# A change to a kernel

A Trainium2 kernel in Tile for eight cores. Each change is traced through the code before it is run; then its result is given, and at the end why.

## The inputs

From the reference program:

~~~python
D_MODEL = 1024
BATCH = 1
SEQ = 2048
DEPTH = 1
N_HEADS = 16
N_KV_HEADS = 4
HEAD_DIM = 64
ATTN_WIDTH = N_HEADS * HEAD_DIM
KV_WIDTH = N_KV_HEADS * HEAD_DIM
WINDOW = 128
BLOCK = 128
REL_BUCKETS = 32
REL_MAX_DIST = 128
NEG_INF = -1e30
HYENA_WIDTH = 1024
HYENA_ORDER = 2
SHORT_CONV = 3
FILTER_EMB = 33
FILTER_HIDDEN = 64
DECAY_FAST = 0.3
DECAY_SLOW = 1.5
DECAY_TARGET = 1e-2
N_BRANCHES = 2
SPLIT_SIZES = (ATTN_WIDTH, KV_WIDTH, KV_WIDTH, ATTN_WIDTH,
               (HYENA_ORDER + 1) * HYENA_WIDTH, HYENA_WIDTH, N_BRANCHES * D_MODEL)
IN_COLS = ATTN_WIDTH + 2 * KV_WIDTH + ATTN_WIDTH + (HYENA_ORDER + 1) * HYENA_WIDTH + HYENA_WIDTH + N_BRANCHES * D_MODEL
DEEPNORM_ALPHA = (2 * DEPTH) ** 0.25
DEEPNORM_BETA = (8 * DEPTH) ** -0.25
LN_EPS = 1e-5
kernel_name = "hybrid_swa_hyena_deepnorm_encoder"
_drawn_inputs = setup_float32
def setup_float32(seed: int = 0) -> dict:
    key = jax.random.key(0)
    ks = jax.random.split(key, 24)
    f32 = jnp.float32
    nrm = lambda k, shape, sc: jax.random.normal(k, shape, f32) * sc
    L_ = DEPTH
    C3 = (HYENA_ORDER + 1) * HYENA_WIDTH
    return {
        "x": nrm(ks[0], (BATCH, SEQ, D_MODEL), 1.0),
        "w_in": nrm(ks[1], (L_, D_MODEL, IN_COLS), D_MODEL ** -0.5),
        "rel_bias": nrm(ks[2], (REL_BUCKETS, N_HEADS), 0.5),
        "attn_sink": nrm(ks[3], (L_, N_HEADS), 0.5),
        "conv_w": nrm(ks[4], (L_, SHORT_CONV, C3), SHORT_CONV ** -0.5),
        "conv_b": nrm(ks[5], (L_, C3), 0.01),
        "filt_w1": nrm(ks[6], (L_, FILTER_EMB, FILTER_HIDDEN), FILTER_EMB ** -0.5),
        "filt_b1": nrm(ks[7], (L_, FILTER_HIDDEN), 0.1),
        "filt_w2": nrm(ks[8], (L_, FILTER_HIDDEN, FILTER_HIDDEN), FILTER_HIDDEN ** -0.5),
        "filt_b2": nrm(ks[9], (L_, FILTER_HIDDEN), 0.1),
        "filt_w3": nrm(ks[10], (L_, FILTER_HIDDEN, FILTER_HIDDEN), FILTER_HIDDEN ** -0.5),
        "filt_b3": nrm(ks[11], (L_, FILTER_HIDDEN), 0.1),
        "filt_w4": nrm(ks[12], (L_, FILTER_HIDDEN, 2 * HYENA_WIDTH), 0.05 * FILTER_HIDDEN ** -0.5),
        "filt_freq": 1.0 + nrm(ks[13], (L_, FILTER_HIDDEN), 0.05),
        "hyena_skip": nrm(ks[14], (L_, HYENA_WIDTH), 1.0),
        "w_branch_attn": nrm(ks[15], (L_, ATTN_WIDTH, D_MODEL), DEEPNORM_BETA * ATTN_WIDTH ** -0.5),
        "w_branch_hyena": nrm(ks[16], (L_, HYENA_WIDTH, D_MODEL), DEEPNORM_BETA * HYENA_WIDTH ** -0.5),
        "w_out": nrm(ks[17], (L_, D_MODEL, D_MODEL), DEEPNORM_BETA * D_MODEL ** -0.5),
        "ln_g": 1.0 + nrm(ks[18], (L_, D_MODEL), 0.01),
        "ln_b": nrm(ks[19], (L_, D_MODEL), 0.01),
    }
def setup_float32(seed=0):
    import zlib
    import numpy as np
    out = dict(_drawn_inputs(seed))
    spreads = {}
    factors = {'rel_bias': 8.0,
     'attn_sink': 8.0,
     'conv_b': 31.504,
     'filt_b1': 8.0,
     'filt_b2': 7.515,
     'filt_b3': 7.564,
     'filt_freq': 8.0,
     'w_branch_attn': 4.906,
     'ln_g': 33.704,
     'ln_b': 32.981}
    for name, (base, spread) in spreads.items():
        noise = np.random.default_rng([zlib.crc32(name.encode()), seed]).standard_normal(out[name].shape)
        drawn = base * np.exp(spread * noise) if base else spread * noise
        out[name] = __import__('jax').numpy.asarray(drawn.astype(out[name].dtype))
    for name, factor in factors.items():
        out[name] = (out[name] * factor).astype(out[name].dtype)
    return out
def setup_inputs():
    return {k: jnp.asarray(v).astype(jnp.bfloat16) for k, v in setup_float32(0).items()}
~~~

## The kernel

This version passes the check below.

~~~python
import math
import ml_dtypes
import numpy as np
import concourse.bass as bass
from concourse import mybir
BF = mybir.dt.bfloat16
F32 = mybir.dt.float32
AF = mybir.ActivationFunctionType
ALU = mybir.AluOpType
AX = mybir.AxisListType
bf16 = ml_dtypes.bfloat16
RG = [list(range(8))]
SEQ = 2048
ALPHA = 2.0 ** 0.25
NEG = -1e30
ROUND = 1.5 * 2.0 ** 23
def input_shard_spec():
    return {"x": (None, ("core_a", "core_b", "hbm"), None)}
def _t5_bucket(rel):
    half, max_exact = 16, 8
    ret = (rel > 0).astype(np.int32) * half
    n = np.abs(rel)
    n_safe = np.maximum(n, 1).astype(np.float32)
    large = max_exact + (np.log(n_safe / max_exact) / math.log(128 / max_exact) * (half - max_exact)).astype(np.int32)
    large = np.minimum(large, half - 1)
    return (ret + np.where(n < max_exact, n, large)).astype(np.int32)
def _constants():
    fl = np.arange(512)
    fo = np.stack([fl.reshape(4, 128), 1023 - fl.reshape(4, 128)], 1).reshape(-1)
    wof = lambda f: 2 * np.pi * (f + 0.5) / 4096
    sof = lambda f: (-1.0) ** f
    te = np.concatenate([4 * np.arange(256), 4 * np.arange(256) + 2])
    to = 2 * np.arange(512) + 1
    we, wo, se_, so_ = wof(fl), wof(fo), sof(fl), sof(fo)
    ce = np.cos(np.outer(te, we))
    ce[0] *= 0.5
    se = se_ * np.sin(np.outer(te, we))
    co = np.cos(np.outer(to, wo))
    so = so_ * np.sin(np.outer(to, wo))
    c1 = np.cos(1024 * we)
    se[0] = c1
    fte = np.stack([ce, se]).reshape(2, 4, 128, 512).transpose(2, 1, 0, 3).reshape(128, 4096)
    fto = np.stack([co, so]).reshape(2, 4, 128, 1024).transpose(2, 1, 0, 3).reshape(128, 8192)
    ft = np.concatenate([fte, fto], 1)
    ite = np.stack([np.cos(np.outer(we, te)), se_[:, None] * np.sin(np.outer(we, te))]) / 2048.0
    ito = np.stack([np.cos(np.outer(wo, to)), so_[:, None] * np.sin(np.outer(wo, to))]) / 2048.0
    ite = ite.reshape(2, 4, 128, 512).transpose(2, 1, 0, 3).reshape(128, 4096)
    ito = ito.reshape(2, 8, 128, 512).transpose(2, 1, 0, 3).reshape(128, 8192)
    it = np.concatenate([ite, ito], 1)
    c1col = np.stack([c1.reshape(4, 128).T, -c1.reshape(4, 128).T], 1).reshape(128, 8) / 2048.0
    rows = c1[None]
    tl = np.stack([np.stack([te, 2048 - te]), np.stack([to, 2048 - to])])
    tl[0, 1, 0] = 1024
    tl = tl.reshape(-1)
    f32 = np.float32
    bands = 16
    t = np.linspace(0.0, 1.0, SEQ, dtype=f32)[:, None]
    wv = (f32(2.0 * math.pi) * np.arange(SEQ, dtype=f32)[:, None] / f32(SEQ)).astype(f32)
    fb = np.linspace(1e-4, bands - 1, bands, dtype=f32)[None, :]
    ph = (fb * wv).astype(f32).astype(np.float64)
    z = np.concatenate([t, np.cos(ph).astype(f32), -np.sin(ph).astype(f32)], -1)
    feat = z[tl].T.reshape(33, 8, 256).transpose(1, 0, 2)
    max_decay = math.log(1e-2) / 0.3
    min_decay = math.log(1e-2) / 1.5
    deltas = np.abs(np.linspace(min_decay, max_decay, 1024, dtype=f32))
    dec = np.exp(-t.astype(np.float64) * deltas[None].astype(np.float64))
    d = dec[tl].reshape(2, 2, 4, 128, 1024).copy()
    d[0, 0, 0, 0] *= 2.0
    d[0, 1, 0, 0] = dec[1024]
    d = d.reshape(16, 128, 8, 128).transpose(2, 1, 0, 3)
    eye = np.eye(128)
    sel = np.zeros((128, 128))
    sel[np.arange(128) % 64, np.arange(128)] = 1.0
    ids = np.concatenate([eye, eye, -eye, eye[::-1], sel], 1)
    rel = np.arange(512) - 255
    oh = np.zeros((33, 512))
    valid = np.abs(rel) <= 128
    b = _t5_bucket(rel)
    oh[b[valid], np.arange(512)[valid]] = 1.0
    oh[32, ~valid] = NEG
    c = lambda a, dt=bf16: np.ascontiguousarray(a.astype(dt))
    return dict(ft=c(ft), it=c(it), c1col=c(c1col), rows=c(rows), feat=c(feat, f32), dec=c(d), ids=c(ids), oh=c(oh))
def kernel(tc, ins, outs):
    nc = tc.nc
    out = outs[0]
    cn = {k: nc.inline_tensor(v, name="hk_" + k) for k, v in _constants().items()}
    bvec = nc.dram_tensor("hk_bvec", [2, 512], BF)
    x = ins["x"][0]
    w_in = ins["w_in"][0].rearrange("(k p) c -> p k c", p=128)
    gpid = nc.gpsimd.partition_id()
    ds = bass.ds
    sdma, gdma, adma = nc.sync.dma_start, nc.gpsimd.dma_start, nc.scalar.dma_start
    with tc.sbuf_pool(name="big", bufs=1) as big, tc.sbuf_pool(name="cst", bufs=1) as cst, \
            tc.sbuf_pool(name="t4", bufs=8) as t4p, tc.sbuf_pool(name="wk", bufs=2) as wk, \
            tc.psum_pool(name="pmm", bufs=2) as pmm, tc.psum_pool(name="ptr", bufs=1) as ptr, \
            tc.psum_pool(name="psc", bufs=2) as psc, tc.psum_pool(name="pft", bufs=2) as pft, \
            tc.psum_pool(name="ppv", bufs=1) as ppv:
        def t4(name, shape=(128, SEQ), dt=BF):
            return t4p.tile(list(shape), dt, name=name, tag="t4")
        KB = 1024
        oA, oB, oC, oD, oE, oG, oM = 0, 32 * KB, 56 * KB, 80 * KB, 94 * KB, 110 * KB, 118 * KB
        epos = [oC]
        def early(name, shape, dt):
            nb = int(np.prod(shape[1:])) * (4 if dt == F32 else 2)
            t = big.tile(list(shape), dt, name=name, offset=epos[0])
            epos[0] += (nb + 31) // 32 * 32
            assert epos[0] <= oD
            return t
        xT = big.tile([128, 8, 4, 8, 64], BF, name="xT", offset=oA)
        ft = big.tile([128, 12288], BF, name="ftab", offset=oB)
        fte = ft[:, 0:4096].rearrange("p (b j s f) -> p b j s f", b=2, j=2, s=2)
        fto = ft[:, 4096:].rearrange("p (j s i a f) -> p j s i a f", j=4, s=2, i=4, a=2)
        wA = big.tile([128, 7, 8, 128], BF, name="wA", offset=oD)
        gates = big.tile([128, 16, 256], BF, name="gates", offset=oG)
        mg = big.tile([128, 8, 256], BF, name="mg", offset=oM)
        xmine = cst.tile([128, 4, 8, 64], BF, name="xmine")
        xs = [big.tile([128, 1024], BF, name=f"xs{j}", offset=oE + 8 * KB + 2 * KB * j) for j in range(2)]
        GB = {0: 4608, 1: 3584, 2: 2560, 3: 5632, 4: 0, 6: 1536}
        def load_w(g):
            if g == 5:
                half = (pid // 2) * 64
                sdma(out=wA[:, 5, :, 0:64], in_=w_in[:, :, ds(1024 + half, 64)])
                sdma(out=wA[:, 5, :, 64:128], in_=w_in[:, :, ds(1280 + half, 64)])
            else:
                sdma(out=wA[:, g, :, :], in_=w_in[:, :, ds(GB[g] + pid * 128, 128)])
        wb = {}
        def load_wb(d2):
            wb[d2] = big.tile([128, 8, 256], BF, name=f"wb{d2}", offset=oE + 4 * KB * (d2 % 4))
            c = 6656 + 256 * d2
            sdma(out=wb[d2][:], in_=w_in[:, :, c:c + 256])
        ids = cst.tile([128, 640], BF, name="ids")
        ident = ids[:, 0:128]
        adma(out=ident, in_=cn["ids"][:, 0:128])
        for j in range(2):
            sdma(out=xs[j][:], in_=x[128 * j:128 * j + 128, :])
        pid = nc.sync.partition_id()
        warm = cst.tile([1, 8], F32, name="warm")
        nc.vector.memset(warm[:], 0.0)
        nc.scalar.activation(warm[:], warm[:], AF.Silu)
        load_w(0)
        load_w(1)
        mrow = early("mrow", [32, 128], BF)
        nc.vector.memset(mrow[:], 0.0)
        prow = early("prow", [32, 128], BF)
        nc.vector.memset(prow[:], 0.0)
        cw = ins["conv_w"][0].rearrange("j (g c) -> j g c", g=3)
        cb = ins["conv_b"].rearrange("a (g c) -> a g c", g=3)
        w1b = early("w1b", [33, 64], BF)
        adma(out=w1b[:], in_=ins["filt_w1"][0])
        for i, nm in enumerate(["filt_b1", "filt_b2", "filt_b3", "filt_freq"]):
            n = 2 if i >= 2 else 1
            adma(out=mrow[i:i + 1, 0:64 * n].rearrange("a (n c) -> a n c", n=n),
                 in_=ins[nm][:, :].unsqueeze(1).to_broadcast([1, n, 64]))
        feat = early("feat", [33, 256], F32)
        gdma(out=feat[:], in_=cn["feat"][ds(gpid, 1)].rearrange("a p f -> (a p) f"))
        w2b = early("w2b", [64, 64], BF)
        adma(out=w2b[:], in_=ins["filt_w2"][0])
        w3b = early("w3b", [64, 2, 64], BF)
        adma(out=w3b[:], in_=ins["filt_w3"][0].unsqueeze(1).to_broadcast([64, 2, 64]))
        for j in range(3):
            gdma(out=prow[3 * j:3 * j + 3, :], in_=cw[j, :, ds(gpid * 128, 128)])
        gdma(out=prow[9:12, :], in_=cb[0, :, ds(gpid * 128, 128)])
        rb = early("rb", [33, 2], BF)
        nc.vector.memset(rb[:], 1.0)
        gdma(out=rb[0:32, :], in_=ins["rel_bias"][:, ds(gpid * 2, 2)])
        oh = early("oh", [33, 512], BF)
        gdma(out=oh[:], in_=cn["oh"][:])
        def mm_psum(name):
            return pmm.tile([128, 512], F32, name=name, tag="mm")
        def ft_psum(name):
            return pft.tile([128, 512], F32, name=name, tag="ft")
        def gate_unit(d2):
            ps = mm_psum("gps")
            for a in range(2):
                for k in range(8):
                    nc.tensor.matmul(ps[:, 256 * a:256 * a + 256], wb[d2][:, k, 128 * a:128 * a + 128],
                                     xmine[:, :, k, :], start=(k == 0), stop=(k == 7))
            nc.scalar.activation(gates[:, 2 * d2:2 * d2 + 2, :].rearrange("p a b -> p (a b)"), ps[:], AF.Tanh, scale=0.5)
        with tc.manual_schedule(engines={mybir.EngineType.PE}):
            for j in range(2):
                tp = (ptr, psc)[j].tile([128, 8, 128], BF, name="xtp", tag=("tr", "sc")[j])
                for k in range(8):
                    nc.tensor.transpose(tp[:, k, :], xs[j][:, 128 * k:128 * k + 128], ident)
                for h in range(2):
                    (nc.vector.tensor_copy if h == 0 else nc.scalar.copy)(xmine[:, 2 * j + h], tp[:, :, 64 * h:64 * h + 64])
            nc.vector.tensor_copy(wA[:, 4, 0, 0:1], xmine[:, 3, 0, 0:1])
            with tc.collective(replica_groups=RG, shared_outs=[xT[:]], sems=4) as cc:
                incs = []
                for i in range(4):
                    incs.append(cc.remote_dma_broadcast_einops(xT[:, :, i], xmine[:, i], remote_sem=cc.sems[i],
                                                               repeat="R p k f -> S p R k f"))
                for i in range(4):
                    cc.wait_inc(cc.sems[i], incs[i], acquire=[xT[:, :, i]])
            for g in (4, 5):
                load_w(g)
            sink = cst.tile([128, 2], BF, name="sink")
            sdma(out=ids[:, 128:640], in_=cn["ids"][:, 128:640])
            sdma(out=sink[:], in_=ins["attn_sink"][0:1, ds(pid * 2, 2)].to_broadcast([128, 2]))
            w4 = early("w4", [128, 256], BF)
            w4d = ins["filt_w4"][0]
            sdma(out=w4[0:64, 0:128], in_=w4d[:, ds(pid * 128, 128)])
            sdma(out=w4[64:128, 0:128], in_=w4d[:, ds(1024 + pid * 128, 128)])
            skip = cst.tile([1, 128], BF, name="skip")
            sdma(out=skip[:], in_=ins["hyena_skip"][:, ds(pid * 128, 128)])
            load_w(6)
            rows = cst.tile([1, 512], BF, name="rows")
            sdma(out=rows[:], in_=cn["rows"][:])
            c1col = cst.tile([128, 8], BF, name="c1col")
            sdma(out=c1col[:], in_=cn["c1col"][:])
            dec = cst.tile([128, 16, 128], BF, name="dec", tag="dec")
            sdma(out=dec[:], in_=cn["dec"][ds(pid, 1)].rearrange("a p j c -> (a p) j c"))
            load_w(2)
            load_w(3)
            for q in range(6):
                sdma(out=ft[:, 2048 * q:2048 * q + 2048], in_=cn["ft"][:, 2048 * q:2048 * q + 2048])
            for d2 in range(4):
                load_wb(d2)
            def proj(g, q):
                ps = mm_psum("pj")
                for k in range(8):
                    nc.tensor.matmul(ps[:], wA[:, g, k, :], xT[:, 2 * q:2 * q + 2, :, k, :],
                                     start=(k == 0), stop=(k == 7))
                return ps
            par = cst.tile([128, 32], F32, name="par")
            mpar = cst.tile([128, 32], F32, name="mpar")
            def small_params(row, dst):
                pp = ptr.tile([128, 8, 128], BF, name="pp", tag="tr")
                nc.tensor.transpose(pp[:, 0, 0:32], row[:, :], ids[0:32, 0:32])
                nc.vector.tensor_copy(dst[:], pp[:, 0, 0:32])
            conv_in = {}
            def conv_u(g):
                u = early("u", [128, SEQ + 2], BF) if g < 2 else t4("u", (128, SEQ + 2))
                nc.gpsimd.memset(u[:, 0:1], 0.0)
                nc.gpsimd.memset(u[:, SEQ + 1:SEQ + 2], 0.0)
                conv_in[g] = u
                return u
            def conv_chunk(g, q):
                u = conv_in[g] if g in conv_in else conv_u(g)
                ps = proj(g, q)
                nc.scalar.copy(u[:, 1 + 512 * q:513 + 512 * q], ps[:])
            def conv_finish(g, gi):
                u = conv_in[g]
                c0 = t4("c0")
                for hh in range(2):
                    cs = slice(1024 * hh, 1024 * hh + 1024)
                    nc.scalar.activation(c0[:, cs], u[:, 1 + 1024 * hh:1025 + 1024 * hh], AF.Identity,
                                         scale=par[:, 3 + gi:4 + gi], bias=par[:, 9 + gi:10 + gi])
                    for tap, o in ((0, 0), (2, 2)):
                        tmp = wk.tile([128, 1024], BF, name="ctmp", tag="th")
                        nc.vector.tensor_scalar(tmp[:], u[:, 1024 * hh + o:1024 * hh + o + 1024],
                                                par[:, 3 * tap + gi:3 * tap + gi + 1], None, op0=ALU.mult)
                        nc.vector.tensor_add(c0[:, cs], c0[:, cs], tmp[:])
                return c0
            qT = t4("qT")
            kT = t4("kT")
            kv = t4("kv")
            vt = cst.tile([128, 16, 64], BF, name="vt")
            def q_chunk(q):
                ps = proj(4, q)
                nc.scalar.mul(qT[:, 512 * q:512 * q + 512], ps[:], 0.125)
            def kv_chunk(q):
                cs = slice(512 * q, 512 * q + 512)
                ps = proj(5, q)
                nc.vector.tensor_copy(kv[:, cs], ps[:])
            def kv_chunk2(q):
                cs = slice(512 * q, 512 * q + 512)
                ps = psc.tile([128, 512], F32, name="kdup", tag="sc")
                nc.tensor.matmul(ps[:], ids[:, 512:640], kv[:, cs], start=True, stop=True)
                nc.scalar.copy(kT[:, cs], ps[:])
                tp = ptr.tile([128, 8, 128], BF, name="vtp", tag="tr")
                for j in range(4):
                    b = 4 * q + j
                    nc.tensor.transpose(tp[:, j, 0:64], kv[64:128, 128 * b:128 * b + 128], ids[64:128, 64:128])
                nc.vector.tensor_copy(vt[:, 4 * q:4 * q + 4, :], tp[:, 0:4, 0:64])
            def silu(g, dst, q):
                ps = proj(g, q)
                nc.scalar.activation(dst[:, 512 * q:512 * q + 512], ps[:], AF.Silu)
            frs = cst.tile([128, 1], F32, name="frs")
            w1 = early("w1", [33, 64], F32)
            w2 = early("w2", [64, 64], F32)
            w3 = early("w3", [64, 128], F32)
            hmine = early("hmine", [128, 256], BF)
            tt_ = early("mlp_t", [128, 256], F32)
            kk_ = early("mlp_k", [128, 256], F32)
            hh_ = early("mlp_h", [64, 256], F32)
            def mlp_prep():
                small_params(mrow, mpar)
                nc.vector.tensor_scalar(frs[:], mpar[:, 3:4], 1.0 / (2 * math.pi), None, op0=ALU.mult)
                nc.vector.tensor_copy(w1[:], w1b[:])
                nc.vector.tensor_copy(w2[:], w2b[:])
                nc.vector.tensor_copy(w3[:], w3b[:].rearrange("p a b -> p (a b)"))
            def mlp_layer(l):
                w, np_ = [(w1, 64), (w2, 64), (w3, 128)][l]
                ps = ppv.tile([128, 512], F32, name="mlp", tag="pv")
                nc.tensor.matmul(ps[0:np_, 0:256], w[:], (feat if l == 0 else hh_)[:], start=True, stop=True)
                nc.vector.tensor_scalar(tt_[0:np_], ps[0:np_, 0:256], mpar[0:np_, l:l + 1], frs[0:np_],
                                        op0=ALU.add, op1=ALU.mult)
                nc.vector.tensor_scalar(kk_[0:np_], tt_[0:np_], ROUND, None, op0=ALU.add)
                nc.vector.tensor_scalar(kk_[0:np_], kk_[0:np_], ROUND, None, op0=ALU.subtract)
                nc.vector.tensor_sub(tt_[0:np_], tt_[0:np_], kk_[0:np_])
                nc.scalar.activation(hh_[:] if l < 2 else hmine[:], tt_[0:np_], AF.Sin, scale=6.2831845)
            uv = [conv_u(g)[:, 1:SEQ + 1].rearrange("p (r i f) -> p r i f", r=8, i=4) for g in range(2)]
            def conv_piece(g, i):
                ps = mm_psum("pj")
                for k in range(8):
                    nc.tensor.matmul(ps[:], wA[:, g, k, :], xT[:, :, i, k, :], start=(k == 0), stop=(k == 7))
                (nc.scalar.copy if g == 0 else nc.vector.tensor_copy)(uv[g][:, :, i, :],
                                                                      ps[:].rearrange("p (r f) -> p r f", r=8))
            mlp_prep()
            mlp_layer(0)
            conv_piece(0, 0)
            mlp_layer(1)
            conv_piece(1, 0)
            mlp_layer(2)
            conv_piece(0, 1)
            conv_piece(1, 1)
            small_params(prow, par)
            for i in (2, 3):
                conv_piece(0, i)
                conv_piece(1, i)
            h3 = early("h3", [128, 8, 256], BF)
            with tc.collective(replica_groups=RG, shared_outs=[h3[:]], sems=1) as cc:
                (r0,) = cc.sems
                inc = cc.remote_dma_broadcast_einops(h3[:], hmine[:], remote_sem=r0, repeat="R p f -> S p R f")
                cc.wait_inc(r0, inc, acquire=[h3[:]])
            ps = ppv.tile([128, 512], F32, name="bvp", tag="pv")
            nc.tensor.matmul(ps[0:2, :], rb[:], oh[:], start=True, stop=True)
            bv = early("bv", [2, 512], BF)
            nc.vector.tensor_copy(bv[:], ps[0:2, :])
            gdma(out=bvec[:, :], in_=bv[:])
            biasr = early("biasr", [128, 2, 384], BF)
            for h in range(2):
                gdma(out=biasr[:, h, :], in_=bass.AP(bvec, 512 * h, [[1, 128], [1, 384]]))
            hvc = conv_finish(0, 2)
            for q in range(4):
                q_chunk(q)
                kv_chunk(q)
                if q > 0:
                    kv_chunk2(q - 1)
                if q == 1:
                    x1c = conv_finish(1, 1)
            bias = cst.tile([128, 2, 384], BF, name="bias")
            for h in range(2):
                ps = ft_psum("bflip")
                nc.tensor.matmul(ps[:, 0:384], ids[:, 384:512], biasr[:, h, :], start=True, stop=True)
                nc.vector.tensor_copy(bias[:, h, :], ps[:, 0:384])
            nsink = cst.tile([128, 2], F32, name="nsink")
            nc.vector.tensor_scalar(nsink[:], sink[:], -1.0, None, op0=ALU.mult)
            kv_chunk2(3)
            z = hvc
            nc.vector.tensor_mul(z[:], hvc[:], x1c[:])
            zr = x1c
            nc.vector.tensor_copy(zr[:, 0:1024], z[:, 1:1025][:, ::-1])
            dt = cst.tile([128, 8, 4, 128], BF, name="dt", tag="dtpm")
            w4v = w4[:].rearrange("p (s c) -> p s c", s=2)
            h3f = h3[:].rearrange("p a b -> p (a b)")
            def samples(pr, half, jj):
                ps = ft_psum("hg")
                psv = ps[:].rearrange("p (a s c) -> p a s c", a=2, s=2)
                for a in range(2):
                    m = (pr * 2 + half) * 4 + jj + a
                    rhs = w4v if half == 0 else w4v[:, ::-1, :]
                    nc.tensor.matmul(psv[:, a], h3f[:, 128 * m:128 * m + 128], rhs, start=True, stop=True)
                m0 = (pr * 2 + half) * 4 + jj
                dv = dec[:, m0:m0 + 2, :].unsqueeze(2).to_broadcast([128, 2, 2, 128])
                o = dt[:, pr * 4 + jj:pr * 4 + jj + 2]
                o = o[:, :, 0:4:3, :] if half == 0 else o[:, :, 1:3, :]
                nc.vector.tensor_tensor(o, psv, dv, op=ALU.mult)
            def sample_fix():
                ps = ft_psum("hx")
                nc.tensor.matmul(ps[0:1, 0:256], h3f[:, 0:1], w4[:], start=True, stop=True)
                hrow = early("hrow", [1, 256], F32)
                nc.vector.tensor_copy(hrow[:], ps[0:1, 0:256])
                nc.vector.tensor_add(hrow[:, 0:128], hrow[:, 0:128], hrow[:, 128:256])
                nc.vector.scalar_tensor_tensor(dt[0:1, 0, 0], skip[:], 2.0, hrow[:, 0:128], op0=ALU.mult, op1=ALU.add)
                nc.vector.tensor_copy(dt[0:1, 0, 3], dt[0:1, 0, 1])
                nc.vector.memset(dt[0:1, 0, 1], 0.0)
            kf = cst.tile([128, 4, 2, 512], BF, name="kf")
            eo, bfn = [], [0]
            def butterfly(pe, po, dst):
                if not eo:
                    eot = cst.tile([128, 4, 512], BF, name="eo", tag="dec")
                    eo.extend(eot[:, k] for k in range(4))
                ee, oo = eo[2 * (bfn[0] % 2)], eo[2 * (bfn[0] % 2) + 1]
                bfn[0] += 1
                nc.scalar.copy(ee, pe[:])
                nc.scalar.copy(oo, po[:])
                ev = wk.tile([128, 512], BF, name="ev", bufs=1)
                nc.vector.tensor_add(ev[:, 0:256], ee[:, 0:256], ee[:, 256:512])
                nc.vector.tensor_sub(ev[:, 256:512], ee[:, 0:256], ee[:, 256:512])
                nc.vector.tensor_add(dst[:, 0], ev[:], oo)
                nc.vector.tensor_sub(dst[:, 1], ev[:], oo)
            kst = {}
            def k_even(i):
                fs = slice(128 * i, 128 * i + 128)
                pe = ft_psum("kpe")
                for b in range(2):
                    o = pe[:, 256 * b:256 * b + 256]
                    for j in range(2):
                        dd = dt[:, 2 * b + j]
                        for s in range(2):
                            nc.tensor.matmul(o, fte[:, b, j, s, fs], dd[:, 2 * s:2 * s + 2].rearrange("p s c -> p (s c)"),
                                             start=(j == 0 and s == 0), stop=(j == 1 and s == 1))
                kst[i] = pe
            def k_odd(i):
                po = ft_psum("kpo")
                for a in range(2):
                    o = po[:, 256 * a:256 * a + 256]
                    for j in range(4):
                        dd = dt[:, 4 + j]
                        for s in range(2):
                            nc.tensor.matmul(o, fto[:, j, s, i, a], dd[:, 2 * s:2 * s + 2].rearrange("p s c -> p (s c)"),
                                             start=(j == 0 and s == 0), stop=(j == 3 and s == 1))
                butterfly(kst[i], po, kf[:, i])
            ag = t4("ag")
            sg = t4("sg")
            yA = qT
            blk = {}
            def a_qk(n):
                kb0, kb1 = max(0, n - 1), min(16, n + 2)
                nb = kb1 - kb0
                nk = 128 * nb
                b0 = 128 * (kb0 - n + 1)
                pool, tag = ((psc, "sc"), (pft, "ft"))[n % 2]
                sc = [pool.tile([128, 512], F32, name="sc", tag=tag) for h in range(2)]
                for h in range(2):
                    nc.tensor.matmul(sc[h][:, 0:nk], qT[64 * h:64 * h + 64, 128 * n:128 * n + 128],
                                     kT[64 * h:64 * h + 64, 128 * kb0:128 * kb1], start=True, stop=True)
                Ps, Ss = [], []
                for h in range(2):
                    S = wk.tile([128, 385], F32, name="S", bufs=2)
                    nm = wk.tile([128, 1], F32, name="nm", bufs=3)
                    nc.gpsimd.tensor_copy(S[:, nk:nk + 1], nsink[:, h:h + 1])
                    nc.vector.tensor_tensor_reduce(S[:, 0:nk], sc[h][:, 0:nk], bias[:, h, b0:b0 + nk], -1.0,
                                                   nsink[:, h:h + 1], op0=ALU.add, op1=ALU.min, accum_out=nm[:])
                    Ss.append((S, nm))
                for h in range(2):
                    S, nm = Ss[h]
                    P = wk.tile([128, 385], BF, name="P", bufs=4)
                    sm = wk.tile([128, 1], F32, name="sm")
                    nc.scalar.activation(P[:, 0:nk + 1], S[:, 0:nk + 1], AF.Exp, bias=nm[:], scale=-1.0, accum_out=sm[:])
                    rs = wk.tile([128, 1], F32, name="rs")
                    nc.vector.reciprocal(rs[:], sm[:])
                    nc.vector.tensor_scalar(P[:, 0:nk], P[:, 0:nk], rs[:], None, op0=ALU.mult)
                    Ps.append(P)
                blk[n] = (kb0, nb, Ps)
            def a_tr(n):
                kb0, nb, Ps = blk[n]
                tp = ptr.tile([128, 8, 128], BF, name="ptp", tag="tr")
                PT = wk.tile([128, 6, 128], BF, name="PT")
                for h in range(2):
                    for b in range(nb):
                        nc.tensor.transpose(tp[:, h * nb + b, :], Ps[h][:, 128 * b:128 * b + 128], ident)
                nc.scalar.copy(PT[:, 0:2 * nb, :], tp[:, 0:2 * nb, :])
                blk[n] = (kb0, nb, PT)
            pvt = {}
            def a_pv(n):
                kb0, nb, PT = blk[n]
                n4, nn = n // 4, n % 4
                if nn == 0:
                    pvt[n4] = ppv.tile([128, 512], F32, name="pv", tag="pv")
                pv = pvt[n4]
                for b in range(nb):
                    for h in range(2):
                        nc.tensor.matmul(pv[64 * h:64 * h + 64, 128 * nn:128 * nn + 128], vt[:, kb0 + b, :],
                                         PT[:, h * nb + b, :], start=(b == 0), stop=(b == nb - 1),
                                         skip_group_check=True)
                if nn == 3:
                    nc.vector.tensor_tensor(yA[:, 512 * n4:512 * n4 + 512], pv[:], ag[:, 512 * n4:512 * n4 + 512],
                                            op=ALU.mult)
            nc.scalar.copy(w4[:, 128:256], w4[:, 0:128])
            nc.vector.tensor_scalar(w4[64:128, 128:256], w4[64:128, 128:256], -1.0, None, op0=ALU.mult)
            zt = t4("zt", (128, 8, 2, 128))
            def z_fold(pr, jj):
                ps = ft_psum("zf")
                for a in range(2):
                    m = jj + a
                    t0, st = (512 * (m % 2) + 2 * (m // 2), 4) if pr == 0 else (256 * m + 1, 2)
                    n = 127 * st + 1
                    o = ps[:, 256 * a:256 * a + 256]
                    nc.tensor.matmul(o, z[:, 1024 + t0:1024 + t0 + n:st], ids[:, 0:256], start=True, stop=False)
                    nc.tensor.matmul(o, zr[:, t0:t0 + n:st], ids[:, 128:384], start=False, stop=True)
                nc.scalar.copy(zt[:, pr * 4 + jj:pr * 4 + jj + 2].rearrange("p a s c -> p (a s c)"), ps[:])
            def z_zero():
                ps = ft_psum("z0")
                nc.tensor.matmul(ps[0:1, 0:256], z[:, 0:1], ids[:, 128:384], start=True, stop=True)
                nc.vector.tensor_copy(z0[:], ps[0:1, 0:256])
                nc.vector.tensor_copy(zt[0:1, 0, 1], ps[0:1, 128:256])
            z0 = cst.tile([1, 256], BF, name="z0")
            pm = cst.tile([128, 8, 2, 256], BF, name="pm", tag="dtpm")
            pme, pmo = pm[:, 0:4], pm[:, 4:8]
            def z_pair(i):
                fs = slice(128 * i, 128 * i + 128)
                pe = ft_psum("zpe")
                for b in range(2):
                    for s in range(2):
                        o = pe[:, 256 * b + 128 * s:256 * b + 128 * s + 128]
                        for j in range(2):
                            nc.tensor.matmul(o, fte[:, b, j, s, fs], zt[:, 2 * b + j, s], start=(j == 0),
                                             stop=(j == 1 and (b or s) == 1))
                        if b == 0 and s == 0:
                            nc.tensor.matmul(o, rows[:, fs], z0[:, 0:128], start=False, stop=True)
                po = ft_psum("zpo")
                for a in range(2):
                    for s in range(2):
                        o = po[:, 256 * a + 128 * s:256 * a + 128 * s + 128]
                        for j in range(4):
                            nc.tensor.matmul(o, fto[:, j, s, i, a], zt[:, 4 + j, s], start=(j == 0), stop=(j == 3))
                xf = wk.tile([128, 2, 512], BF, name="xf")
                butterfly(pe, po, xf)
                t1 = wk.tile([128, 2, 512], BF, name="t1", bufs=1)
                t2 = wk.tile([128, 2, 512], BF, name="t2", bufs=1)
                v4 = lambda t: t.rearrange("p h (a s c) -> p (h a) s c", a=2, s=2)
                nc.vector.tensor_mul(t1[:], xf[:], kf[:, i])
                nc.vector.tensor_mul(v4(t2[:]), v4(xf[:]), v4(kf[:, i])[:, :, ::-1, :])
                a1, a2, y4 = v4(t1[:]), v4(t2[:]), v4(xf[:])
                nc.vector.tensor_sub(y4[:, :, 0, :], a1[:, :, 0, :], a1[:, :, 1, :])
                nc.vector.tensor_add(y4[:, :, 1, :], a2[:, :, 0, :], a2[:, :, 1, :])
                nc.vector.tensor_add(t1[:, 0], xf[:, 0], xf[:, 1])
                nc.vector.tensor_sub(pmo[:, i].rearrange("p a s -> p (a s)"), xf[:, 0], xf[:, 1])
                nc.vector.tensor_add(pme[:, i, 0], t1[:, 0, 0:256], t1[:, 0, 256:512])
                nc.vector.tensor_sub(pme[:, i, 1], t1[:, 0, 0:256], t1[:, 0, 256:512])
            silu(6, ag, 0)
            for half in range(2):
                for jj in (0, 2):
                    samples(0, half, jj)
            silu(6, ag, 1)
            for half in range(2):
                for jj in (0, 2):
                    samples(1, half, jj)
            sample_fix()
            for q in (2, 3):
                silu(6, ag, q)
                z_fold(q - 2, 0)
                z_fold(q - 2, 2)
            z_zero()
            def k_pair(i):
                k_even(i)
                k_odd(i)
            it = big.tile([128, 12288], BF, name="itab", offset=oC)
            for q in range(6):
                sdma(out=it[:, 2048 * q:2048 * q + 2048], in_=cn["it"][:, 2048 * q:2048 * q + 2048])
            ite = it[:, 0:4096].rearrange("p (i s b n) -> p i s b n", i=4, s=2, b=2)
            ito = it[:, 4096:].rearrange("p (i a s n) -> p i a s n", i=4, a=2, s=2)
            for i in range(4):
                k_pair(i)
                if i == 3:
                    silu(3, sg, 2)
                    a_qk(0)
                z_pair(i)
                if i < 3:
                    silu(3, sg, (0, 1, 3)[i])
            conv_chunk(2, 0)
            a_qk(1)
            conv_chunk(2, 1)
            yh = t4("yh")
            ic = {}
            def inv_zero():
                p0 = mm_psum("ip0")
                for i in range(4):
                    for cs in range(2):
                        nc.tensor.matmul(p0[:, 0:1], pme[:, i, 0, 128 * cs:128 * cs + 128],
                                         c1col[:, 4 * cs + i:4 * cs + i + 1], start=(i == 0 and cs == 0),
                                         stop=(i == 3 and cs == 1))
                nc.vector.tensor_copy(yh[:, 0:1], p0[:, 0:1])
            def inv_mm(pr, s):
                ps = mm_psum("inv")
                cs = slice(128 * s, 128 * s + 128)
                if pr == 0:
                    for b in range(2):
                        for i in range(4):
                            nc.tensor.matmul(ps[:, 256 * b:256 * b + 256], pme[:, i, b, cs], ite[:, i, s, b, :],
                                             start=(i == 0), stop=(i == 3))
                else:
                    for i in range(4):
                        for a in range(2):
                            nc.tensor.matmul(ps[:], pmo[:, i, a, cs], ito[:, i, a, s, :], start=(i == 0 and a == 0),
                                             stop=(i == 3 and a == 1))
                if s == 0:
                    ec = wk.tile([128, 512], F32, name="ec", tag="th")
                    nc.scalar.copy(ec[:], ps[:])
                    ic[pr] = ec
                    return
                ec, pn = ic[pr], ps
                if pr == 0:
                    for b in range(2):
                        h = slice(256 * b, 256 * b + 256)
                        e0 = 1024 - 2 * b
                        nc.vector.tensor_sub(yh[:, e0 - 1020:e0 + 1:4][:, ::-1], ec[:, h], pn[:, h])
                        nc.vector.tensor_add(yh[:, 1024 + 2 * b:1024 + 2 * b + 1021:4], ec[:, h], pn[:, h])
                else:
                    nc.vector.tensor_sub(yh[:, 1:1024:2][:, ::-1], ec[:], pn[:])
                    nc.vector.tensor_add(yh[:, 1025:2048:2], ec[:], pn[:])
            yAall = t4("yAall", (128, 8, 256))
            yHall = t4("yHall", (128, 8, 256))
            yHx = {}
            def exchange(cc, sem, src, dst):
                inc = cc.remote_dma_broadcast_einops(dst[:], src[:].rearrange("p (s f) -> p s f", s=8), remote_sem=sem,
                                                     rearrange="R p S f -> S p R f")
                cc.wait_inc(sem, inc, acquire=[dst[:]])
            def finish_h():
                yH = yHx["c"]
                nc.vector.tensor_mul(yH[:], yH[:], sg[:])
                nc.vector.tensor_mul(yH[:], yh[:], yH[:])
                with tc.collective(replica_groups=RG, shared_outs=[yHall[:]], sems=1) as cc:
                    exchange(cc, cc.sems[0], yH, yHall)
            wbo = []
            def load_branches():
                for i, nm in enumerate(["w_branch_attn", "w_branch_hyena"]):
                    t = big.tile([128, 8, 1024], BF, name=nm, offset=oA + 16 * KB * i)
                    for k in range(0, 8, 2):
                        sdma(out=t[:, k:k + 2], in_=ins[nm][0].rearrange("(k p) c -> p k c", p=128)[:, k:k + 2])
                    wbo.append(t)
            units = []
            for q in (2, 3):
                units.append((2.1, lambda q=q: conv_chunk(2, q)))
            units.append((0, load_branches))
            units.append((0, lambda: yHx.update(c=conv_finish(2, 0))))
            units.append((0.2, inv_zero))
            units.append((1.1, lambda: inv_mm(0, 0)))
            units.append((1.1, lambda: inv_mm(0, 1)))
            units.append((2.1, lambda: inv_mm(1, 0)))
            units.append((2.1, lambda: inv_mm(1, 1)))
            units.append((0, finish_h))
            for d2 in range(4):
                units.append((2.1, lambda d2=d2: gate_unit(d2)))
            units.append((0, lambda: [load_wb(d2) for d2 in (4, 5, 6, 7)]))
            for d2 in (4, 5, 6, 7):
                units.append((2.1, lambda d2=d2: gate_unit(d2)))
            total = sum(u[0] for u in units)
            done = [0.0]
            def fill(upto):
                while units and done[0] < upto:
                    d, f = units.pop(0)
                    f()
                    done[0] += d
            for n in range(16):
                a_tr(n)
                if n < 14:
                    a_qk(n + 2)
                fill(total * (n + 1) / 16 if n < 15 else 1e9)
                a_pv(n)
            wout = big.tile([128, 8, 1024], BF, name="wout", offset=oE)
            for k in range(0, 8, 2):
                sdma(out=wout[:, k:k + 2], in_=ins["w_out"][0].rearrange("(k p) c -> p k c", p=128)[:, k:k + 2])
            lgb = t4("lgb", (128, 2, 1024))
            lng, lnb = lgb[:, 0], lgb[:, 1]
            sdma(out=lng, in_=ins["ln_g"][0:1, :].to_broadcast([128, 1024]))
            sdma(out=lnb, in_=ins["ln_b"][0:1, :].to_broadcast([128, 1024]))
            xr = {}
            CH = [(0, 128), (128, 64), (192, 64)]
            for c, (t0, nt) in enumerate(CH):
                xr[c] = t4(f"xr{c}", (128, 1024))
                sdma(out=xr[c][0:nt], in_=x[t0:t0 + nt, :])
            epst = cst.tile([128, 1], F32, name="epst")
            nc.vector.tensor_scalar(epst[:], gates[:, 15, 255:256], 0.0, 4.0 * 1e-5, op0=ALU.mult, op1=ALU.add)
            nc.scalar.activation(warm[:, 0:1], epst[0:1], AF.Sqrt)
            ov = out[0].rearrange("(r t) c -> t r c", r=8)
            every = [big.tile([128, 8, 1024], BF, name=f"every{c}", offset=oB + 16 * KB * c) for c in range(3)]
            def branch_mm(ps, i, ysrc, d0, n, ts_):
                nt = ts_.stop - ts_.start
                for a in range(n):
                    for k in range(8):
                        nc.tensor.matmul(ps[:, nt * a:nt * a + nt], wbo[i][:, k, 128 * (d0 + a):128 * (d0 + a) + 128],
                                         ysrc[:, k, ts_], start=(k == 0), stop=(k == 7))
            def branch_h(d0):
                ps = mm_psum("bph")
                branch_mm(ps, 1, yHall, d0, 2, slice(0, 256))
                nc.vector.scalar_tensor_tensor(mg[:, d0:d0 + 2, :], gates[:, 8 + d0:10 + d0, :], 1.0,
                                               ps[:].rearrange("p (a b) -> p a b", a=2), op0=ALU.add, op1=ALU.mult)
            def branch_a(c, t0, nt):
                ts_ = slice(t0, t0 + nt)
                npk = 512 // nt
                for d0 in range(0, 8, npk):
                    ps = mm_psum("bps")
                    branch_mm(ps, 0, yAall, d0, npk, ts_)
                    m = wk.tile([128, npk, nt], BF, name="mh", tag="xf")
                    nc.vector.scalar_tensor_tensor(m[:], gates[:, d0:d0 + npk, ts_], 1.0,
                                                   ps[:].rearrange("p (a b) -> p a b", a=npk),
                                                   op0=ALU.add, op1=ALU.mult)
                    nc.vector.tensor_add(mg[:, d0:d0 + npk, ts_], mg[:, d0:d0 + npk, ts_], m[:])
            fins = {}
            def project(c, t0, nt):
                ts_ = slice(t0, t0 + nt)
                rt = t4("rt", (128, 1024), F32)
                st = wk.tile([128, 2, 6], F32, name="st")
                for hf in range(2):
                    po = psc.tile([128, 512], F32, name="po", tag="sc")
                    for d in range(8):
                        nc.tensor.matmul(po[0:nt], mg[:, d, ts_], wout[:, d, 512 * hf:512 * hf + 512],
                                         start=(d == 0), stop=(d == 7))
                    hs = slice(512 * hf, 512 * hf + 512)
                    nc.vector.scalar_tensor_tensor(rt[0:nt, hs], xr[c][0:nt, hs],
                                                   2.0 * ALPHA, po[0:nt], op0=ALU.mult, op1=ALU.add)
                    nc.vector.bn_stats(st[0:nt, hf], rt[0:nt, hs])
                mv = wk.tile([128, 2], F32, name="mv")
                nc.vector.bn_aggr(mv[0:nt], st[0:nt].rearrange("p a b -> p (a b)"))
                rstd = wk.tile([128, 1], F32, name="rstd")
                nc.scalar.activation(rstd[0:nt], mv[0:nt, 1:2], AF.Sqrt, bias=epst[0:nt])
                nc.vector.reciprocal(rstd[0:nt], rstd[0:nt])
                fin = t4("fin", (128, 1024))
                nc.vector.scalar_tensor_tensor(rt[0:nt], rt[0:nt], mv[0:nt, 0:1], lng[0:nt],
                                               op0=ALU.subtract, op1=ALU.mult)
                nc.vector.scalar_tensor_tensor(fin[0:nt], rt[0:nt], rstd[0:nt], lnb[0:nt], op0=ALU.mult, op1=ALU.add)
                fins[c] = fin
            def send(c, t0, nt):
                fin, dst = fins[c], every[c]
                inc = cc.remote_dma_broadcast_einops(dst[0:nt], fin[0:nt], remote_sem=cc.sems[1 + c],
                                                     repeat="R p f -> S p R f")
                cc.wait_inc(cc.sems[1 + c], inc, acquire=[dst[0:nt]])
                for r in range(0, 8, 4):
                    sdma(out=ov[t0:t0 + nt, r:r + 4], in_=dst[0:nt, r:r + 4])
            with tc.collective(replica_groups=RG, shared_outs=[yAall[:]] + [e[:] for e in every], sems=4) as cc:
                exchange(cc, cc.sems[0], yA, yAall)
                for d0 in (0, 2, 4, 6):
                    branch_h(d0)
                branch_a(0, *CH[0])
                project(0, *CH[0])
                branch_a(1, *CH[1])
                send(0, *CH[0])
                project(1, *CH[1])
                branch_a(2, *CH[2])
                send(1, *CH[1])
                project(2, *CH[2])
                send(2, *CH[2])
~~~

## The check

Each version is built for the chip and then run in the instruction-level simulator with its race detector on. The run must end, and the outputs must be finite and agree with the reference within bounds. A version can fail by a data race, a semaphore race, a deadlock, NaN or inf, wrong values, a read of memory that it has not written, or a refusal by the build. The simulator fills memory that was never written with NaN and refuses most reads of bytes that still belong to an earlier tile. Tile gives a tile its slot at its first write; tiles of one tag take their slots in the order in which the code first writes them, while other ready work may be reordered; a deadlock over slots is found when the kernel is built. The race detector takes semaphore waits and drains, with what follows from them, as order. Queue order serves between TensorE's matmuls and transposes, except in the row-tile case below; on another engine it does not order a compute instruction's write after an earlier compute instruction's read, whatever the distance. It also counts as data races, when nothing orders them, two engines on one PSUM bank and 32-partition quadrant, reads included; two matmuls from different row tiles of one tiling mode into one bank and quadrant; and two Pool instructions in which different Q7 cores both read or both write the same 16 partitions, the cores being counted from each operand's start partition. A wait on an engine's compute instruction covers its earlier compute instructions. Most reads of SBUF or PSUM bytes last written under another tensor's name are refused, padding included.

## Change 1, to the kernel above

~~~diff
--- before.py
+++ after.py
@@ -3,6 +3,7 @@
 import numpy as np
 import concourse.bass as bass
 from concourse import mybir
+from concourse.replica_groups import PhysicalAddress, get_dma_mask_from_physical, logical_to_physical_core_id
 BF = mybir.dt.bfloat16
 F32 = mybir.dt.float32
 AF = mybir.ActivationFunctionType
@@ -705,9 +706,18 @@
                 fins[c] = fin
             def send(c, t0, nt):
                 fin, dst = fins[c], every[c]
-                inc = cc.remote_dma_broadcast_einops(dst[0:nt], fin[0:nt], remote_sem=cc.sems[1 + c],
-                                                     repeat="R p f -> S p R f")
-                cc.wait_inc(cc.sems[1 + c], inc, acquire=[dst[0:nt]])
+                for arm in tc.SwitchCoreId([mybir.EngineType.Pool]):
+                    r = arm.logical % 8
+                    to = logical_to_physical_core_id(arm.logical - r, arm.node_id_4, trn_type="TRN2")
+                    pa = PhysicalAddress.from_phys(to)
+                    cc.remote_dma(dst[0:nt, r], fin[0:nt], remote_sem=cc.sems[1 + c], pid=pa.pnc, routing_id=pa.rid,
+                                  dma_engine_mask=get_dma_mask_from_physical(int(arm) % 128, to))
+                    if r == 0:
+                        total = 0
+                        for r2 in range(8):
+                            frm = logical_to_physical_core_id(arm.logical + r2, arm.node_id_4, trn_type="TRN2")
+                            total += get_dma_mask_from_physical(frm, to).bit_count()
+                        cc.wait_inc(cc.sems[1 + c], total, acquire=[dst[0:nt]])
                 for r in range(0, 8, 4):
                     sdma(out=ov[t0:t0 + nt, r:r + 4], in_=dst[0:nt, r:r + 4])
             with tc.collective(replica_groups=RG, shared_outs=[yAall[:]] + [e[:] for e in every], sems=4) as cc:
~~~

### Trace

1. Hunk one adds an import of `PhysicalAddress`, `get_dma_mask_from_physical` and `logical_to_physical_core_id`. It touches no buffer. Hunk two replaces, in `send`, the broadcast of `fin` to all cores and its unconditional wait. The replacement is a Pool switch over core ids, one `cc.remote_dma` per arm into `dst[0:nt, r]`, and a `cc.wait_inc` only under `if r == 0`. It touches `every[0..2]`, `fins[0..2]`, `cc.sems[1..3]` and the two `sdma` stores to `ov`, whose lines are unchanged. No PSUM bank, pool tag or tile shape changes.

2. Names and shapes. `total` is assigned inside `send`, so it is local and does not disturb the outer `total` used by `fill`. That one was last read in the `n` loop, which is finished by then. `r` is reused by the store loop, after the switch. `dst[0:nt, r]` is [nt, 1024] bf16 and `fin[0:nt]` is [nt, 1024] bf16; for c = 0, nt = 128, and for c = 1 and 2, nt = 64. Both sides are SBUF and partitions come from dim 0, starting at partition 0 on each side. The operands are legal for a DMA. The inside of the imported helpers is not printed.

3. Who receives? `to = logical_to_physical_core_id(arm.logical - r, ...)` with `r = arm.logical % 8`. For logical 0: r = 0, target 0, slot 0. For logical 3: r = 3, target 0, slot 3. For logical 7: r = 7, target 0, slot 7. Every sender in the group aims at logical core 0. Slots 0 to 7 of core 0's `every[c]` are each written once, with the same order of sources as `"R p f -> S p R f"` gave. Core 0's data is therefore complete and laid out as before.

4. Does core 0's wait count what arrives? Each sender uses the mask `get_dma_mask_from_physical(int(arm) % 128, to)`. The waiter sums `get_dma_mask_from_physical(frm, to).bit_count()` over r2 = 0..7, with `frm` built from `arm.logical + r2` and arm.logical being the root. The eight pairs (frm, to) are the same eight pairs that send, its own included, provided `int(arm) % 128` is that core's physical id. If each participating engine adds one, as the Trainium skill's DMA page describes for completion counting, the sum closes. Whether the remote form uses exactly that count is not printed. Each chunk has its own semaphore, 1 + c = 1, 2, 3, so no chunk's increments fill another's wait. No semaphore race shows.

5. Can the missing waits hang a core? Cores 1 to 7 no longer wait on `cc.sems[1 + c]`, and nobody increments those semaphores on them, because all sends go to core 0. Nothing there waits for an increment that never comes. Core 0 waits for eight senders, and each sender has `fin` from `project(c, ...)`, which depends only on `yHall`, `yAall` and local data, all still delivered by broadcasts. No cycle appears.

6. Is the write into core 0's `every[c]` safe against older users of the same bytes? `every[c]` is listed in `shared_outs` of the same `tc.collective` as before, which is where peers learn that the memory is free. That list is unchanged, and the new sends stand inside the same block. The remaining question is the source: `fin` is read by one DMA instead of eight copies, and its slot is a `t4` slot that nothing allocated after it is shown to need early. This place gives no fault.

7. Who reads `every[c]` after the switch? The lines are `for r in range(0, 8, 4):` and `sdma(out=ov[t0:t0 + nt, r:r + 4], in_=dst[0:nt, r:r + 4])`. They stand after the `for arm` loop at the level of `send`, outside any `if r == 0`, so every core issues them. For c = 0 on core 3, the trips are `dst[0:128, 0:4]` and `dst[0:128, 4:8]`, all eight slots.

8. Who wrote those slots on core 3? By step 3, nobody: its own `fin` goes to core 0's slot 3 and no peer targets core 3. The broadcast that used to fill them is the removed block, and its wait went with it. No other line in the code writes `every[c]`. Even core 3's own slot is empty.

9. What lies in the bytes? `every[0]` is at oB = 32 KiB and each tile takes 16 KiB per partition, so the three cover 32–48, 48–64 and 64–80 KiB. `ft` occupies 32–56 KiB (12288 × 2 bytes), so `every[0]` overlies bytes written as `ftab`. `every[1]` overlies the tail of `ftab` up to 56 KiB, then `itab` from oC = 56 KiB. `itab` runs from 56 to 80 KiB, so all of `every[2]` overlies it. On cores 1 to 7 these bytes were last written under `ftab` and `itab`, and the check refuses such a read.

10. Could something make that read harmless? `acquire=[dst[0:nt]]` stands only under `r == 0`, so on core 3 not even the acquire is executed. If the refusal did not happen, cores 1 to 7 would store Fourier table entries into `ov`, finite but wrong. Whether the check compares only core 0's copy is not printed, but the refusal concerns the read itself and does not depend on which output is compared.

11. The other chunks, briefly. `send(1)` and `send(2)` repeat the fault on 64 partitions with `every[1]` and `every[2]`. On core 0 all three chunks have a wait between the arrivals and the stores.

12. Weighing. Counts, slots and semaphores on core 0 hold together. The fault certain on every schedule is that seven cores store from `every[c]`, which on them is never written and still holds the table data of `ftab` and `itab`. The first to meet it is `send(0)`'s store. A refused read is expected. Behind it stand wrong values, should the simulator let the stale bytes through, and a pass only if the other cores are not really run. A builder refusal of a wait inside one arm is a smaller possibility.

Verdict before the run: it reads memory that it has not written, or goes out of bounds (chance of passing: 9 in 100).

### Result

The version read memory that it had not written, or went out of bounds.

~~~text
concourse.bass_interp.WorkerFailure: Worker process crashed during simulation: 2 (exit code 1), 3 (exit code 1), 4 (exit code 1), 5 (exit code 1), 6 (exit code 1), 7 (exit code 1), 8 (exit code 1)
Worker 2 raised RuntimeError: Attempt to read data for sbuf tensor every0_1941 (id: 294) accessed memory that's potentially conflicting with
- ftab_124 (line 111, id: 7)
(The other workers' errors are in this exception's `raised`, and on stderr.)
~~~

## Trying a fix

Steps 7 to 9 found this fault. Worker 2's message names `every0_1941` over `ftab_124`; workers 2 to 8 crashed and worker 1 is not listed. The stores must run only where the arrivals land, in the `if r == 0` arm, for all three chunks.

~~~diff
--- before.py
+++ after.py
@@ -719,6 +719,6 @@
                             total += get_dma_mask_from_physical(frm, to).bit_count()
                         cc.wait_inc(cc.sems[1 + c], total, acquire=[dst[0:nt]])
-                for r in range(0, 8, 4):
-                    sdma(out=ov[t0:t0 + nt, r:r + 4], in_=dst[0:nt, r:r + 4])
+                        for r4 in range(0, 8, 4):
+                            gdma(out=ov[t0:t0 + nt, r4:r4 + 4], in_=dst[0:nt, r4:r4 + 4])
             with tc.collective(replica_groups=RG, shared_outs=[yAall[:]] + [e[:] for e in every], sems=4) as cc:
                 exchange(cc, cc.sems[0], yA, yAall)
~~~

Only the root reads `every[c]`, behind its own arm's count. The stores go through `gdma` because the switch covers only Pool; waiting there delays the root's next send, but no peer's send of the same chunk needs that one, so no cycle arises. The main risk is that cores 1 to 7 now leave `ov` unwritten: if their outputs are compared too, NaN or wrong values follow. The sum of mask bits may also miss the real count. Chance of passing: 56 in 100.

The patched version passed the check.

The run confirms that the reads on cores 1 to 7 were the fault and that the summed mask counts hold in the simulator; the patched version was not run on a chip. The patch cures the fault in all three chunks. The pass does not show why unwritten `ov` on cores 1 to 7 is accepted.

## Why change 1 failed

The rule that decides the case comes from the check: most reads of SBUF or PSUM bytes last written under another tensor's name are refused, these stores' reads among them. Before the change, `repeat="R p f -> S p R f"` filled all eight slots of `every[c]` on every core, and the wait's `acquire` put each core's stores after those arrivals.

On a chip the seven cores would send Fourier table bytes to their `ov`. That is wrong data wherever their output is kept or shared with core 0; the printed code does not show which, and it was not run.

The trace in hindsight. The forecast was right. Steps 7 to 9 decided it.

Step 5 is false in "Cores 1 to 7 no longer wait". `cc.wait_inc` by default executes nothing itself; it makes later reads and writes of `dst[0:nt]` wait. In the failing version the stores stand after the join of the arms, where a dependent waits for the largest count over the arms, and the join pads the other arms up to it. That padding, which step 5 leaves out, is why no increment from a peer is needed on cores 1 to 7. The conclusion of no hang is unharmed.

Step 10 makes too much of "not even the acquire is executed" on core 3, for the same reason: the wait after the join covers the stores on every core. It could not help, because no data arrives on cores 1 to 7. Steps 2 and 4 rested on unprinted helpers, and step 4 on an unprinted count. The patched version keeps those lines, so the check accepts them.

The second outcome, stale values stored into `ov`, is gone from the patched version on cores 1 to 7, which now store nothing there.

To carry over. When a broadcast becomes a send to one core, list every later read of the destination on the cores that no longer receive, and check that each is confined to the receiver or reads only bytes that its core has written in another way under that tensor's name.
